# A change to a kernel

A Trainium2 kernel in raw Bass. Each change is traced through the code before it is run; then its result is given, and at the end why.

## The inputs

From the reference program:

~~~python
D_MODEL = 2048
BATCH = 1
SEQ = 256
DEPTH = 1
HG_HEADS = 8
HG_KDIM = 128
HG_VDIM = 128
HG_QF = HG_HEADS * HG_KDIM
HG_WIDTH = HG_HEADS * HG_VDIM
HG_CHUNK = 64
AT_HEADS = 16
AT_KV_HEADS = 2
AT_HEAD_DIM = 64
AT_GROUP = AT_HEADS // AT_KV_HEADS
AT_WIDTH = AT_HEADS * AT_HEAD_DIM
AT_KV_WIDTH = AT_KV_HEADS * AT_HEAD_DIM
WINDOW = 128
BLOCK = 128
D_FF = 4 * D_MODEL
EPS = 1e-6
SPLIT_SIZES = (HG_QF, HG_QF, HG_WIDTH, HG_WIDTH, AT_WIDTH, AT_KV_WIDTH, AT_KV_WIDTH, D_MODEL, D_MODEL)
D_IN = sum(SPLIT_SIZES)
N_DIFF_HEADS = 8
DIFF_QK_DIM = 64
DIFF_V_DIM = 2 * DIFF_QK_DIM
N_DSA_HEADS = 8
DSA_HEAD_DIM = 128
N_IDX_HEADS = 16
IDX_DIM = 64
INDEX_TOPK = 256
D_FF_2 = ((8 * D_MODEL // 3 + 255) // 256) * 256
ROPE_THETA = 500000.0
ROPE_FRACTION = 4
Q_BLOCK = 128
ADA_CHUNKS = 6
RMS_EPS = 1e-6
DIFF_Q = N_DIFF_HEADS * 2 * DIFF_QK_DIM
DIFF_K = N_DIFF_HEADS * 2 * DIFF_QK_DIM
DIFF_V = N_DIFF_HEADS * DIFF_V_DIM
DSA_Q = N_DSA_HEADS * DSA_HEAD_DIM
IDX_K = IDX_DIM
def setup_inputs(seed=0):
    out = dict(first_inputs(seed))
    for name, value in second_inputs(seed + 1).items():
        if name != "x":
            out[name + "_2"] = value
    return out
def setup_inputs(seed=0):
    import zlib
    import numpy as np
    out = dict(_drawn_inputs(seed))
    spreads = {}
    factors = {'q_norm': 3.48,
     'k_norm': 3.366,
     'sinks': 6.792,
     'g_attn_pre_2': 3.259,
     'g_attn_post_2': 4.676,
     'g_ffn_pre_2': 3.479,
     'g_ffn_post_2': 4.841,
     'lambda_q1_2': 64.0,
     'lambda_k1_2': 200.0,
     'lambda_q2_2': 4.103,
     'g_diff_sub_2': 5.543}
    for name, (base, spread) in spreads.items():
        noise = np.random.default_rng([zlib.crc32(name.encode()), seed]).standard_normal(out[name].shape)
        drawn = base * np.exp(spread * noise) if base else spread * noise
        out[name] = __import__('jax').numpy.asarray(drawn.astype(out[name].dtype))
    for name, factor in factors.items():
        out[name] = (out[name] * factor).astype(out[name].dtype)
    return out
~~~

## The kernel

This version passes the check below. Parts that the changes do not touch are left out, as marked.

~~~python
from contextlib import ExitStack
import numpy as np
import concourse.bass as bass
from concourse import mybir
F32 = mybir.dt.float32
F32R = mybir.dt.float32r
I32 = mybir.dt.int32
ACT = mybir.ActivationFunctionType
ALU = mybir.AluOpType
AX = mybir.AxisListType
P = 128
T = 256
# ... lines 13 to 18 left out
SC = 3 * P
QT = (slice(0, P), slice(P, SC))
KEYS = (P, T)
Z_HQ, Z_HF, Z_HI, Z_HG, Z_AQ, Z_AK, Z_AV, Z_AK_RAW, Z_MIX = 0, 8, 16, 24, 32, 40, 42, 43, 32
Z_DQ, Z_DK, Z_DV, Z_SQ, Z_SK, Z_SV, Z_IQ, Z_IKW, Z_IK, Z_FF2 = 0, 8, 16, 24, 32, 33, 34, 42, 43, 32
# ... lines 24 to 29 left out
    def __init__(self, before, steps, wide=None):
# ... lines 31 to 68 left out
ADA_FOLDED, ADA_OUT, ADA_BACK, ADA_CLOSED = ({at_half + later: m for m, at_half in enumerate(ADA_FOLDS_AT)}
# ... lines 70 to 74 left out
def build(nc, x, norm_mix, w_in, lb_logits, hg_norm, q_norm, k_norm, sinks, w_hg_out, w_at_out,
# ... lines 76 to 84 left out
    with ctx:
# ... lines 86 to 176 left out
        tok = at("tok", [P, 2, 2, P], F32, 172)
# ... lines 178 to 184 left out
        pt1 = at("pt1", [P, 4, 3 * P], F32, 112)
        vt1 = at("vt1", [P, 2, P], F32, 118)
# ... lines 187 to 196 left out
        ps = ctx.enter_context(nc.psum_tensor("ps", [P, 8, 512], F32))
        sems = {}
        def sem(name):
            if name not in sems:
                sems[name] = ctx.enter_context(nc.semaphore(name))
            return sems[name]
# ... lines 203 to 217 left out
        def _(sp):
            slots = raw[:].rearrange("p s (k n) -> p s k n", k=KT_PANEL)
            def load(p, slot, parts):
                sp.wait_ge(wl_ready, 2 * p + 2)
                for n, (c0, width, src) in enumerate(parts):
# ... lines 223 to 229 left out
            def small(dst, src, signal=small_loaded):
                loads[signal] += 1
                sp.dma_start(dst, src).then_inc(signal, 16)
            def small_arrays():
# ... lines 234 to 242 left out
                for i, v in enumerate((lambda_q1_2, lambda_k1_2, lambda_q2_2, lambda_k2_2)):
# ... lines 244 to 266 left out
            for q in range(4):
                for i, w in enumerate((whg, wat)):
# ... lines 269 to 295 left out
            for i, (lay, k0) in enumerate(((L8A, 2), (L8B, 0))):
# ... lines 297 to 317 left out
            for s in range(4):
                for k in range(3):
                    load(tail + 24 + 3 * s + k, (3 * s + k) % 4,
                         [(0, 512, wd2[:, 32 + 4 * k:36 + 4 * k, 512 * s:512 * s + 512])])
            for q in range(4):
                sp.wait_ge(sem("row_updated"), 8 + q + 1)
                sp.dma_start(out[0, 0:P, 512 * q:512 * q + 512], x_back[:, 0, 512 * q:512 * q + 512]
                             ).then_inc(sem("out_stored"), 16)
            sp.wait_ge(sem("out_stored"), 128)
        def feat(i):
            return cols[:, i:i + 1]
        R_OUT, R_A, R_MIXED, R_F, R_FF = range(5)
        FILL_MIX, FILL_MIXED, FILL_FFN, FILL_A, FILL_ATT, FILL_F = range(6)
        pair_norms = ([(Z_AQ + 2 * j, 0, 2 * j, qgain) for j in range(4)]
                      + [(Z_AK, 0, 8, feat(C_KN))] + [(Z_HI + 2 * j, 1, 2 * j, feat(C_HG)) for j in range(4)]
                      + [(Z_DV + 2 * j, 1, 2 * j, gdiff) for j in range(4)])
        PN_Q, PN_HG, PN_DIFF = range(0, 4), range(4, 9), range(9, 13)
        PN_SETS = [PN_Q, PN_HG, PN_DIFF]
        ropes = ([(Z_IQ + 2 * j, 2, 0) for j in range(4)] + [(Z_SK, 1, 1), (Z_IK, 1, 0)]
                 + [(Z_SQ + 2 * j, 2, 1) for j in range(4)] + [(2 * j, 2, 0) for j in range(8)])
        ROPE_AT = dict(zip((20, 22, 28, 29, 30, 31, 36, 38, 44, 46, 51, 53, 58, 59, 66, 68, 74, 75), range(18)))
        ROLL_AT = dict(zip((18, 20, 26, 27, 28, 29, 34, 36, 42, 44, 49, 51, 56, 57, 64, 66, 72, 73), range(18)))
        def roll_rows(w):
            n, heads = (8, (0, 64)) if w == 0 else (16, (0,))
            return [(h + a, h + n - a, n) for h in heads for a in (0, n)]
        def half(m):
            return slice(64 * (m % 2), 64 * (m % 2) + 64)
        def vsems(name):
            return {s: sem(f"{name}_{s}") for s in (
                "scored", "masked", "peaked", "maxed", "expd", "weighted", "turned", "pt_ready", "mixed", "out_hi")}
# ... lines 348 to 353 stand in the diff
        DSA_UNITS = {60 + 3 * u: u for u in range(4)}
        DIFF_UNITS = {76 + 2 * u: u for u in range(8)}
        SECOND_HALVES = 88
        def narrow_tile(i, n):
            return (Z_SQ, Z_SQ + 4, Z_DQ, Z_DQ + 4, Z_DK, Z_DK + 4)[i] + n
        def bank(t, n):
            return 4 * (t % 2) + n
        @block.tensor
        def _(pe):
            def step(p, dp, t, dt, tiles, rhs, panels=4, split=None, after={}):
                pe.wait_ge(tile_summed, 4 * (t + dt) + 4)
                last = len(tiles) - 1
                for h in range(2 * panels):
                    slot = (2 * p + h) % WH_SLOTS
                    if split is not None:
                        pe.wait_ge(split[0], split[1] + 2 * h + 2)
                    pe.wait_ge(wl_ready, 2 * (p + dp) + h + 9)
                    for n, (c0, m) in enumerate(tiles):
                        b = bank(t, n)
                        for kk in range(2):
                            k = 2 * h + kk
                            w0 = 512 * kk + c0
                            nc.tensor.matmul(ps[0:m, b, :], wh[:, slot, w0:w0 + m], rhs(n, k), start=k == 0, stop=False)
                        for kk in range(2):
                            k = 2 * h + kk
                            w0 = 512 * kk + c0
                            mm = nc.tensor.matmul(ps[0:m, b, 0:T], wl[:, slot, w0:w0 + m], rhs(n, k)[:, 0:T],
                                                  start=False, stop=k == 4 * panels - 1)
                        if h == 2 * panels - 1 and n < last:
                            mm.then_inc(tile_done, 1 if n < last - 1 else 4 - last)
# ... lines 384 to 457 left out
            def pair_sums(ns, b, part=None):
                for n in part or ns:
# ... lines 460 to 466 left out
            def pair_spreads(ns, banks, part=None):
                pe.wait_ge(sem("set_inverted"), PN_SETS.index(ns) + 1)
                for i, n in enumerate(ns):
                    if part is not None and n not in part:
# ... lines 471 to 497 left out
            for j in range(4):
                first_turn(j)
            step(0, 0, 0, 0, FULL, from_hs, split=(sem("hs_lo"), 0),
                 after=dict([(h, first_turn_after(4 + h)) for h in range(4)] + [(5, vectors_turn)]))
            pe.wait_ge(sem("hs_lo"), ND)
            pe.wait_ge(sem("cols_ready"), 3)
            step(4, 0, 1, 0, FULL, from_hs)
            def normed_part(k, c0):
                return hs[:, k, c0:c0 + P]
            for s in range(2, 4):
                step(4 * s, 0, s, 0, FULL, from_hs)
            for d in range(2):
                pe.wait_ge(tile_summed, 20 + 4 * d)
                across(d, 16 + 4 * d, 4, 4 * d, normed_part)
            for s in range(6, 10):
                if s < 8:
                    pe.wait_ge(sem("v_ready"), 2 * s - 10)
                step(4 * s, 0, s - 2, 0, FULL, from_hs)
            def query_sums():
                pe.wait_ge(tile_summed, 4 * 9 + 4)
                pair_sums(PN_Q, 4)
            step(40, 0, 8, 0, FULL[:2], from_hs, after={3: query_sums})
            def hg_turn(h):
                e = h % 4
                pe.wait_ge(sem("hg_prepared"), 4 * h + 4)
                if h == 0:
                    pe.wait_ge(sem("pair_normed"), 4)
                else:
                    pe.wait_ge(sem("hg_tok"), h)
                    pe.wait_ge(sem("hg_att"), h)
                for i in range(2):
                    mm = nc.tensor.transpose(ps[:, 4, i * P:(i + 1) * P], ed[:, e, i * P:(i + 1) * P], ident[:])
                mm.then_inc(sem("hg_turned"), 1)
                for i in range(2):
                    mm = nc.tensor.matmul(ps[:, 5, i * P:(i + 1) * P], eb[:, e, i * P:(i + 1) * P],
                                          ea[:, e, i * P:(i + 1) * P], start=True, stop=True)
                mm.then_inc(sem("hg_scored"), 1)
            def hg_states(h):
                pe.wait_ge(sem("hg_tok"), h + 1)
                if h:
# ... lines 538 to 548 stand in the diff
            def hg_out(h):
                pe.wait_ge(sem("hg_att"), h + 1)
                pe.wait_ge(sem("hg_state"), 3 * (h + 1))
                if h:
                    pe.wait_ge(sem("hg_out"), h)
                o = ps[:, 7, 0:T]
                for i in range(2):
                    nc.tensor.matmul(o[:, i * P:(i + 1) * P], z[:, Z_HI + h, i * P:(i + 1) * P], att[:, h % 2, i * P:(i + 1) * P],
                                     start=True, stop=False)
                    for c in range(max(1, 2 * i), 2 * i + 2):
                        mm = nc.tensor.matmul(o[:, 64 * c:64 * c + 64], st[:, h % 2, c - 1, :],
                                              ec[:, h % 4, 64 * c:64 * c + 64], start=False, stop=c == 2 * i + 1)
                mm.then_inc(sem("hg_mixed"), 1)
            def keys_double():
                pe.wait_ge(sem("masks_loaded"), 48)
                pe.wait_ge(sem("hg_tok"), 8)
                for h in range(2):
                    mm = nc.tensor.matmul(ps[:, 4, h * T:(h + 1) * T], dup[:, h, :], z[:, Z_AK_RAW, :],
                                          start=True, stop=True)
                mm.then_inc(sem("keys_doubled"), 1)
            def values_turn():
                pe.wait_ge(sem("hg_out"), 8)
                for kt in range(2):
                    mm = nc.tensor.transpose(ps[:, 7, kt * P:(kt + 1) * P], z[:, Z_AV, kt * P:(kt + 1) * P], ident[:])
                mm.then_inc(sem("v_turned"), 1)
            def swa_scores(u):
                g, heads = unit_heads(u)
                pe.wait_ge(sem("pair_normed"), 9)
                if u:
                    pe.wait_ge(SWA["masked"], 2 * u)
                for j, m in enumerate(heads):
                    for qt in range(2):
                        mm = nc.tensor.matmul(ps[:, 4 + j, QT[qt]],
                                              z[half(m), Z_AQ + 2 * g + m // 2, qt * P:(qt + 1) * P],
                                              z[half(m), Z_AK + g // 2, 0:KEYS[qt]], start=True, stop=True)
                    mm.then_inc(SWA["scored"], 1)
            def swa_turn(u):
                pe.wait_ge(SWA["weighted"], 4 * (u + 1))
                if u:
                    pe.wait_ge(sem("swa_out_lo"), u)
                for j in range(2):
                    for i in range(3):
                        mm = nc.tensor.transpose(ps[:, 6 + j, i * P:(i + 1) * P],
                                                 smw1[:, u % 4, j, i * P:(i + 1) * P], ident[:])
                    mm.then_inc(SWA["turned"], 1)
            def swa_mix(u):
# ... lines 595 to 608 stand in the diff
                    pair_spreads(PN_Q, (4, 5, 6, 7))
                h, later = (n - 2) // 2, n % 2
                if later and 1 <= h <= 8:
                    hg_out(h - 1)
                if 0 <= h < 8:
                    if later:
                        hg_states(h)
                    else:
                        hg_turn(h)
                if n == 20:
                    keys_double()
                if n in (21, 22, 23):
                    pair_sums(PN_HG, 5, part=PN_HG[2 * n - 42:2 * n - 40])
                if n == 24:
                    values_turn()
                if n == 25:
                    pe.wait_ge(sem("v_ready"), 5)
                    pair_spreads(PN_HG, (4, 5, 6, 7), part=PN_HG[:4])
                if n == 26:
                    pair_spreads(PN_HG, (4, 5, 6, 7), part=PN_HG[4:])
                if n % 2 == 0 and (n - 28) // 2 in UNITS:
                    swa_scores((n - 28) // 2)
                if n % 2 == 0 and (n - 34) // 2 in UNITS:
                    swa_turn((n - 34) // 2)
                if n % 2 == 1 and (n - 35) // 2 in UNITS:
                    swa_mix((n - 35) // 2)
            def heads_of_first_after(n):
                return lambda: heads_of_first(n)
            for s in range(8):
                if s < 2:
# ... lines 639 to 674 left out
                across(18 + d, L4.panel + 4 * d, 4, (4, 6, 0, 2)[d], mixed_part,
                       split=(sem("hs_lo"), ND * FILL_MIXED) if d == 0 else None,
                       after={2: out_turn_after(d - 1) if d else mixed_turn_after(3)})
            def ffn_chunk(c):
                t = LF1.step + 4 * c
                for s in range(4):
                    if s < 2:
                        pe.wait_ge(across_summed, 8 * c + 4 + 4 * s)
                    if (c, s) == (0, 0):
                        pe.wait_ge(sem("hs_lo"), ND * FILL_FFN + 8)
                    if (c, s) == (0, 1):
                        pe.wait_ge(sem("rooted"), 1)
                    step(LF1.panel + 4 * s, 32 * c, t + s, 0, FULL, from_hs,
                         split=(sem("hs_lo"), ND * FILL_FFN) if (c, s) == (0, 0) else None,
                         after={1: out_turn_after(3), 4: factors_across} if (c, s) == (0, 0) else {})
                pe.wait_ge(tile_summed, 4 * (t + 4) + 4)
                for d in range(4):
                    if d == 2:
                        pe.wait_ge(tile_summed, 4 * (t + 4) + 8)
                    across(22 + 4 * c + d, LF1.panel + 32 * c + 16 + 4 * d, 4, (4, 6, 0, 2)[d], ff_part,
                           split=(sem("ff_lo"), 16 * c) if d == 0 else None, apart=4 if (c, d) == (3, 3) else 0)
            for c in range(4):
                ffn_chunk(c)
            rows_turns(0)
            def index_prepare():
                pe.wait_ge(tile_summed, 4 * L8B.step + 8)
                nc.tensor.matmul(ps[:, 7, 0:T], dup[0:64, 0, :], z[0:64, Z_IKW, :], start=True, stop=True
                                 ).then_inc(sem("keys_doubled"), 1)
                for kt in range(2):
                    nc.tensor.transpose(ps[:, 6, kt * P:(kt + 1) * P], z[:, Z_SV, kt * P:(kt + 1) * P], ident[:])
# ... lines 705 to 722 stand in the diff
                    pe.wait_ge(sem("rope_done"), 10)
                else:
                    pe.wait_ge(DSA["masked"], 2 * u)
                for j in range(2):
                    for qt in range(2):
                        mm = nc.tensor.matmul(ps[:, 4 + j, QT[qt]], z[:, Z_SQ + 2 * u + j, qt * P:(qt + 1) * P],
                                              z[:, Z_SK, 0:KEYS[qt]], start=True, stop=True)
                    mm.then_inc(DSA["scored"], 1)
            def dsa_turn(u):
                pe.wait_ge(DSA["weighted"], 4 * (u + 1))
                if u:
                    pe.wait_ge(DSA["out_hi"], u)
                for j in range(2):
                    for i in range(3):
                        mm = nc.tensor.transpose(ps[:, 6 + j, i * P:(i + 1) * P],
                                                 smw1[:, u % 4, j, i * P:(i + 1) * P], ident[:])
                    mm.then_inc(DSA["turned"], 1)
            def mix(dst, v, w):
                nc.tensor.matmul(dst[:, 0:P], v[:, 0, :], w[:, 0:P], start=True, stop=True)
                nc.tensor.matmul(dst[:, P:T], v[:, 0, :], w[:, P:2 * P], start=True, stop=False)
                return nc.tensor.matmul(dst[:, P:T], v[:, 1, :], w[:, 2 * P:3 * P], start=False, stop=True)
            def dsa_mix(u):
                pe.wait_ge(DSA["pt_ready"], 2 * (u + 1))
                for j in range(2):
                    mix(ps[:, 6, j * T:(j + 1) * T], vts, pt1[:, 2 * (u % 2) + j, :]).then_inc(DSA["mixed"], 1)
            def diff_scores(u):
                pe.wait_ge(sem("rope_done"), 16 if u < 4 else 18)
                if u:
                    pe.wait_ge(DIFF["masked"], 2 * u)
                for j in range(2):
                    for qt in range(2):
                        mm = nc.tensor.matmul(ps[:, 4 + j, QT[qt]], z[half(j), Z_DQ + u, qt * P:(qt + 1) * P],
                                              z[half(j), Z_DK + u, 0:KEYS[qt]], start=True, stop=True)
                    mm.then_inc(DIFF["scored"], 1)
            def diff_turn(u):
                pe.wait_ge(DIFF["weighted"], 4 * (u + 1))
                if u:
                    pe.wait_ge(DIFF["pt_ready"], u)
                else:
                    pe.wait_ge(DSA["out_hi"], 4)
                for i in range(3):
                    mm = nc.tensor.transpose(ps[:, 6, i * P:(i + 1) * P], smw1[:, u % 4, 0, i * P:(i + 1) * P],
                                             ident[:])
                mm.then_inc(DIFF["turned"], 1)
            def diff_mix(u):
                pe.wait_ge(DIFF["pt_ready"], u + 1)
                pe.wait_ge(sem("v_ready"), 9 if u < 4 else 11)
                if u:
                    pe.wait_ge(DIFF["out_hi"], u)
                mix(ps[:, 7, 0:T], vtd[:, :, u, :], pt1[:, u % 2, :]).then_inc(DIFF["mixed"], 1)
# ... lines 773 to 780 stand in the diff
                    dsa_turn(DSA_UNITS[n - 6])
                if n - 7 in DSA_UNITS:
                    dsa_mix(DSA_UNITS[n - 7])
                if n in DIFF_UNITS:
                    diff_scores(DIFF_UNITS[n])
                if n - 6 in DIFF_UNITS:
                    diff_turn(DIFF_UNITS[n - 6])
                if n - 7 in DIFF_UNITS:
                    diff_mix(DIFF_UNITS[n - 7])
                if n == 94:
                    pe.wait_ge(DIFF["masked"], 16)
                    pair_sums(PN_DIFF, 4, part=PN_DIFF[0:2])
                if n == 97:
                    pair_sums(PN_DIFF, 4, part=PN_DIFF[2:3])
                if n == 98:
                    pair_sums(PN_DIFF, 4, part=PN_DIFF[3:4])
                if n == 100:
                    pe.wait_ge(sem("spread_loaded"), 3)
                    pair_spreads(PN_DIFF, (5, 6, 7, 4))
            pe.wait_ge(across_summed, 36)
            step(L7.panel, 0, L7.step, 0, FULL, from_hs, split=(sem("hs_lo"), ND * FILL_A),
                 after={h: turn_after(0, 3 + h) for h in range(5)})
            step(L7.panel + 4, 0, L7.step + 1, 0, FULL, from_hs)
            step(L7.panel + 8, 0, L7.step + 2, 0, FULL[:2] + [(2 * P, 80)], from_hs)
            def narrow_step(i):
                p = L7N.panel + 4 * i
                if i == 0:
                    pe.wait_ge(tile_summed, 4 * L8B.step + 4)
                for h in range(8):
                    slot = (2 * p + h) % WH_SLOTS
                    pe.wait_ge(wl_ready, 2 * p + h + 9)
                    for n, (c0, m) in enumerate(FULL):
# ... lines 813 to 857 left out
            for c in range(3):
# ... lines 859 to 861 left out
                for s in range(steps):
# ... lines 863 to 869 left out
                    first = (c, s) == (0, 0)
                    step(up + 4 * s, 0, t + s, 0, FULL, from_hs, split=(sem("hs_lo"), ND * FILL_F) if first else None,
                         after={h: turn_after(1, 3 + h) for h in range(5)} if first else {})
# ... lines 873 to 879 left out
        def _(act):
# ... lines 881 to 912 left out
            def copy_halves(t, dt, p_end, dp, widths=(P, P, P, P)):
                last = len(widths) - 1
                for n, m in enumerate(widths):
# ... lines 916 to 957 left out
            def rows_out(a, p_end, b, dst, d):
                for r in range(2):
# ... lines 960 to 963 left out
                    nc.scalar.activation(dst[:, r, 512 * d:512 * d + 512], ps[:, b + r, :], ACT.Copy
# ... lines 965 to 1060 left out
            for s in range(6, 11):
                for h in range(8):
# ... lines 1063 to 1076 left out
                    if (s, h) == (8, 1):
                        act.wait_ge(sem("trig_made"), 6)
                        for part, cols_ in spread_in:
                            act.dma_start(part[:], k_spread[:, cols_]).then_inc(sem("spread_in"), 16)
# ... lines 1081 to 1083 left out
                    if (s, h) == (9, 4):
                        act.wait_ge(sem("spread_in"), 32)
                        for part, cols_ in spread_in:
                            nc.scalar.activation(spread[:, cols_], part[:], ACT.Copy
# ... lines 1088 to 1097 left out
            def hg_token(h):
# ... lines 1099 to 1101 left out
                nc.scalar.activation(tok[:, h % 2, :, :], ps[:, 4, 0:T].rearrange("p (a c) -> p a c", a=2),
# ... lines 1103 to 1105 left out
            def swa_exps(u):
                act.wait_ge(SWA["maxed"], u + 1)
                for j in range(2):
                    for qt in range(2):
                        p = smw1[:, u % 4, j, QT[qt]]
                        i = 2 * j + qt
                        nc.scalar.activation(p, p, ACT.Exp, bias=nmx4[:, u % 4, i:i + 1],
                                             accum_out=su4[:, u % 4, i:i + 1]).then_inc(SWA["expd"], 1)
                nc.scalar.activation(es4[:, u % 4, :], es4[:, u % 4, :], ACT.Exp).then_inc(SWA["expd"], 1)
            def swa_pt(u):
                if u >= 2:
                    act.wait_ge(SWA["mixed"], 2 * (u - 1))
                for j in range(2):
                    act.wait_ge(SWA["turned"], 2 * u + j + 1)
                    nc.scalar.activation(pt1[:, 2 * (u % 2) + j, :], ps[:, 6 + j, 0:3 * P], ACT.Copy
                                         ).then_inc(SWA["pt_ready"], 1)
            def swa_high(u):
                act.wait_ge(sem("ohg_lo"), 8)
                act.wait_ge(SWA["mixed"], 2 * (u + 1))
                nc.scalar.activation(oat[:, u, 0:T], ps[:, 6, 0:T], ACT.Copy).then_inc(SWA["out_hi"], 1)
            def heads_of_first(n):
# ... lines 1127 to 1139 left out
                if n == 24:
                    act.wait_ge(sem("v_turned"), 1)
                    nc.scalar.activation(vt1[:], ps[:, 7, 0:2 * P].rearrange("p (a c) -> p a c", a=2), ACT.Copy
# ... lines 1143 to 1235 left out
                            row_square(8 * R_A + 7, R_A, x_rows, 3, 1, across_summed, 40)
                            row_roots(R_A, 3, OTHERS)
                            hs_high(0, 0)
                            hs_high(0, 1)
                            hs_high(0, 2)
                        feed(2 * p + h + 4, 32 * c)
                        if c == 3 and d and h == 1:
                            row_squares(R_A, x_rows, d - 1, across_summed, 30 + 2 * d)
                            x_spill(d - 1)
            for c in range(4):
                hidden(c)
                down(c)
            x_spill(3)
            act.dma_start(mask[:], k_causal).then_inc(sem("masks_loaded"), 16)
            def rope_roll(r):
                t0, n, w = ropes[r]
                act.wait_ge(sem("rolled_clear"), 1)
                if r < 4:
                    act.wait_ge(tile_summed, 4 * (L7.step + r // 2) + 12)
                elif r == 4:
                    act.wait_ge(tile_summed, 4 * L8B.step + 8)
                elif r == 5:
                    act.wait_ge(sem("keys_ready"), 2)
                else:
                    act.wait_ge(sem("proj_copied"), 2 * (r - 5))
                if r >= 4:
                    act.wait_ge(sem("rope_sin"), r - 3)
                rows = roll_rows(w)
                for i, (to, frm, count) in enumerate(rows):
# ... lines 1265 to 1271 stand in the diff
            def exps(v, u):
                act.wait_ge(v["maxed"], u + 1)
                for j in range(2):
                    for qt in range(2):
                        p = smw1[:, u % 4, j, QT[qt]]
                        i = 2 * j + qt
                        nc.scalar.activation(p, p, ACT.Exp, bias=nmx4[:, u % 4, i:i + 1],
                                             accum_out=su4[:, u % 4, i:i + 1]).then_inc(v["expd"], 1)
            def dsa_pt(u):
                if u >= 2:
                    act.wait_ge(DSA["mixed"], 2 * (u - 1))
                for j in range(2):
                    act.wait_ge(DSA["turned"], 2 * u + j + 1)
                    nc.scalar.activation(pt1[:, 2 * (u % 2) + j, :], ps[:, 6 + j, 0:3 * P], ACT.Copy
                                         ).then_inc(DSA["pt_ready"], 1)
            def dsa_high(u):
                act.wait_ge(DSA["mixed"], 2 * (u + 1))
                nc.scalar.activation(z[:, Z_SQ + 2 * u:Z_SQ + 2 * u + 2, :],
                                     ps[:, 6, :].rearrange("p (a t) -> p a t", a=2), ACT.Copy
                                     ).then_inc(DSA["out_hi"], 1)
            def diff_pt(u):
                act.wait_ge(DSA["mixed"], 8)
                if u >= 2:
                    act.wait_ge(DIFF["mixed"], u - 1)
                act.wait_ge(DIFF["turned"], u + 1)
                nc.scalar.activation(pt1[:, u % 2, :], ps[:, 6, 0:3 * P], ACT.Copy).then_inc(DIFF["pt_ready"], 1)
            def diff_high(u):
                act.wait_ge(DIFF["mixed"], u + 1)
                nc.scalar.activation(z[:, Z_DV + u, :], ps[:, 7, 0:T], ACT.Copy).then_inc(DIFF["out_hi"], 1)
            def attention_high(tiles):
                for j in tiles:
                    src = z[:, (Z_SQ if j < 8 else Z_DV - 8) + j, :]
                    nc.scalar.activation(hs[:, j, 0:T], src, ACT.Copy).then_inc(sem("hs_hi"), 1)
            def heads_of_second(n):
                if n == 25:
                    keys_out(Z_IK, 1, 2, 7)
                    act.wait_ge(sem("v_turned"), 2)
                    nc.scalar.activation(vts[:], ps[:, 6, 0:2 * P].rearrange("p (a c) -> p a c", a=2), ACT.Copy
                                         ).then_inc(sem("v_ready"), 1)
                    nc.scalar.activation(iw, ps[:, 6, 2 * P:2 * P + 32].rearrange("p (a c) -> p a c", a=2), ACT.Copy,
                                         scale=1.0 / 32).then_inc(sem("v_ready"), 1)
                if n < 5:
# ... lines 1314 to 1321 stand in the diff
                                  ).then_inc(sem("row_spilled"), 16)
                if n == 88:
                    act.wait_ge(sem("row_spilled"), 16)
                    act.wait_ge(sem("hs_lo"), ND * FILL_ATT + 8)
                    act.dma_start(ga_row[:], row_spill[0:1, :].to_broadcast([P, D])).then_inc(sem("row_loaded"), 16)
                if n - 1 in DSA_UNITS:
                    exps(DSA, DSA_UNITS[n - 1])
                if n - 6 in DSA_UNITS:
                    dsa_pt(DSA_UNITS[n - 6])
                if n - 7 in DSA_UNITS:
                    dsa_high(DSA_UNITS[n - 7])
                if 81 <= n < 85:
                    act.wait_ge(DSA["out_hi"], 4)
                    act.wait_ge(half_used, 2 * (L7V.panel + 4) + n - 81 + 5)
                    attention_high((2 * n - 162, 2 * n - 161))
                if n == 86:
                    act.wait_ge(sem("rope_sin"), 18)
                    act.dma_start(spread_in2[:], k_spread).then_inc(sem("spread_in"), 16)
                if n == 90:
                    act.wait_ge(sem("spread_in"), 48)
                    nc.scalar.activation(spread[:], spread_in2[:], ACT.Copy).then_inc(sem("spread_loaded"), 1)
                if n - 7 in DIFF_UNITS:
                    diff_high(DIFF_UNITS[n - 7])
                if n - 1 in DIFF_UNITS:
                    exps(DIFF, DIFF_UNITS[n - 1])
                if n - 6 in DIFF_UNITS:
                    diff_pt(DIFF_UNITS[n - 6])
                if n in (88, 92, 96, 97):
                    j = (88, 92, 96, 97).index(n)
                    act.wait_ge(DIFF["out_hi"], 2 * j + 2)
# ... lines 1352 to 1478 left out
        def _(dve):
# ... lines 1480 to 1522 left out
            def total(t, dt, n, dst, m=P, inc=1):
                dve.wait_ge(half_copied, 4 * (t + dt) + n + 1)
                nc.vector.tensor_tensor(dst, ps[0:m, bank(t, n), 0:T], te[0:m, n, :], ALU.add
# ... lines 1526 to 1551 left out
            def row_add(a, p_end, b, dst, src, d, r):
# ... lines 1553 to 1557 left out
                nc.vector.tensor_tensor(dst[:, r, c], src[:, r, c], ps[:, b + r, :], ALU.add).then_inc(across_summed, 1)
            def rows_add(a, p_end, b, dst, src, d):
                for r in range(2):
                    row_add(a, p_end, b, dst, src, d, r)
# ... lines 1562 to 1573 left out
            FILLS = [(R_A, x_rows, a_rows, a1, mod[:, 0:ND], FILL_A), (R_F, x_back, f_rows, a2, mod[:, 48:48 + ND], FILL_F)]
            def rows_normed(f, q, r):
                i, src, dst, _, _, _ = FILLS[f]
                c = slice(512 * q, 512 * q + 512)
                nc.vector.tensor_scalar(dst[:, r, c], src[:, r, c], row_root[i][:, r:r + 1], None, ALU.mult
# ... lines 1579 to 1614 left out
            def pair_scale(ns, banks, part=None):
                for i, n in enumerate(ns):
                    if part is not None and n not in part:
# ... lines 1618 to 1721 left out
            def hg_shift(lo, n):
                b = slice(lo % 4, lo % 4 + n)
                cb = chunked(cum[:, lo:lo + n, :])
                for dst, at_ in ((ea, 31), (ed, 63)):
                    nc.vector.tensor_tensor(chunked(dst[:, b, :]), cb,
# ... lines 1727 to 1733 left out
            def hg_products(h):
                for dst, src in ((ed, Z_HF), (eb, Z_HF), (ea, Z_HQ), (ec, Z_HQ)):
                    if dst is ec:
                        dve.wait_ge(sem("hg_decay"), max(1, h - 2))
                    nc.vector.tensor_tensor(dst[:, h % 4, :], dst[:, h % 4, :], z[:, src + h, :], ALU.mult
# ... lines 1739 to 1752 left out
                        dve.wait_ge(sem("hg_func"), 3)
                        k8 = z[:, Z_HF:Z_HF + 8, :]
                        nc.vector.tensor_scalar(k8, k8, -1.0, 1.0, ALU.mult, ALU.add).then_inc(sem("hg_key"), 1)
                        dve.wait_ge(sem("masks_loaded"), 48)
                    if s == 7 and h in (3, 4, 5, 6):
                        for j in (2 * h - 6, 2 * h - 5):
                            nc.vector.tensor_tensor_scan(cum[:, j, :], scan1[:], cum[:, j, :], 0.0, ALU.mult, ALU.add
                                                         ).then_inc(sem("hg_cum"), 1)
                    if (s, h) == (7, 7):
                        dve.wait_ge(sem("hg_cum"), 8)
                        hg_shift(0, 4)
                    if (s, h) == (8, 2):
                        nc.vector.memset(att[:], 0.0).then_inc(sem("att_cleared"), 1)
                        hg_decay(0, 4, 4)
                        dve.wait_ge(sem("hg_key"), 1)
                    if s == 8 and h in (3, 4, 5, 6):
                        hg_products(h - 3)
                    if (s, h) == (9, 0):
                        link(nc.vector.memset(factors[:].bitcast(F32), 0.0))
                    if (s, h) == (10, 4):
                        pair_invert(PN_Q)
                if s < 10:
                    for n in range(4):
                        total(s - 2, 0, n, z[:, 4 * s + n, :])
            def hg_mask(h):
                dve.wait_ge(sem("hg_scored"), h + 1)
                if h >= 2:
                    dve.wait_ge(sem("hg_mixed"), h - 1)
                nc.vector.copy_predicated(att[:, h % 2, :], hmask[:], ps[:, 5, 0:T]).then_inc(sem("hg_att"), 1)
# ... lines 1782 to 1788 stand in the diff
                        dve.wait_ge(sem("hg_state"), 3 * h + c)
                        ins = nc.vector.scalar_tensor_tensor(
                            out=st[:, h % 2, c, :], in0=st[:, h % 2, c - 1, :],
                            scalar=dl[:, h % 4, c:c + 1], in1=kv, op0=ALU.mult, op1=ALU.add)
                    ins.then_inc(sem("hg_state"), 1)
            def hg_store(h):
                dve.wait_ge(sem("hg_mixed"), h + 1)
                nc.vector.tensor_copy(z[:, Z_HI + h, :], ps[:, 7, 0:T]).then_inc(sem("hg_out"), 1)
            def swa_mask(u):
                g, heads = unit_heads(u)
                b = u % 4
                if u >= 4:
                    dve.wait_ge(SWA["turned"], 2 * (u - 3))
                for j, m in enumerate(heads):
                    dve.wait_ge(SWA["scored"], 2 * u + j + 1)
                    slope = float(np.float32(2.0) ** np.float32(-8.0 * (4 * g + m + 1) / 16))
                    nc.vector.scalar_tensor_tensor(out=smw1[:, b, j, :], in0=mask[:], scalar=-slope,
                                                   in1=ps[:, 4 + j, 0:SC], op0=ALU.mult, op1=ALU.add
                                                   ).then_inc(SWA["masked"], 1)
                dve.wait_ge(SWA["masked"], 2 * u + 2)
                m3, e3 = (a[:, b, :].rearrange("p (m a) -> p m a", a=2) for a in (mx4, es4))
                for qt in range(2):
                    nc.vector.tensor_reduce(m3[:, :, qt], smw1[:, b, :, QT[qt]], AX.X, ALU.max
                                            ).then_inc(SWA["peaked"], 1)
                dve.wait_ge(SWA["peaked"], 2 * u + 2)
                sk = sink_b[:, 2 * u:2 * u + 2].unsqueeze(2).to_broadcast([P, 2, 2])
                link(nc.vector.tensor_tensor(m3, m3, sk, ALU.max))
                link(nc.vector.tensor_tensor(e3, sk, m3, ALU.subtract))
                nc.vector.tensor_scalar(nmx4[:, b, :], mx4[:, b, :], -1.0, None, ALU.mult).then_inc(SWA["maxed"], 1)
            def swa_weigh(u):
                b = u % 4
                dve.wait_ge(SWA["expd"], 5 * (u + 1))
                link(nc.vector.tensor_tensor(su4[:, b, :], su4[:, b, :], es4[:, b, :], ALU.add))
                link(nc.vector.reciprocal(rs4[:, b, :], su4[:, b, :]))
                for j in range(2):
                    for qt in range(2):
                        p = smw1[:, b, j, QT[qt]]
                        i = 2 * j + qt
                        nc.vector.tensor_scalar(p, p, rs4[:, b, i:i + 1], None, ALU.mult
                                                ).then_inc(SWA["weighted"], 1)
            def swa_low(u):
                dve.wait_ge(SWA["out_hi"], u + 1)
# ... lines 1831 to 1837 left out
            def heads_of_first(n):
# ... lines 1839 to 1857 left out
                if n == 25:
                    pair_scale(PN_HG, (4, 5, 6, 7), part=PN_HG[:4])
                if n == 26:
                    pair_scale(PN_HG, (4, 5, 6, 7), part=PN_HG[4:])
# ... lines 1862 to 1959 left out
            def modulate(dst, m0, c0, one):
                link(nc.vector.scalar_tensor_tensor(out=dst, in0=mod[:, m0:m0 + ND], scalar=one,
# ... lines 1962 to 1993 left out
            def index_add(i):
                dve.wait_ge(sem("idx_relu"), i + 1)
                for qt in range(2):
                    if i:
                        dve.wait_ge(sem("idx_added"), 2 * i + qt - 1)
                    nc.vector.scalar_tensor_tensor(out=sc[:, QT[qt]], in0=rl[:, i % 4, QT[qt]],
                                                   scalar=iw[:, qt, i:i + 1], in1=sc[:, QT[qt]],
                                                   op0=ALU.mult, op1=ALU.add).then_inc(sem("idx_added"), 1)
            picked = sem("picked")
            def pick(r):
# ... lines 2004 to 2006 left out
                for find in (True, False):
                    for qt in range(2):
                        if n >= 2:
                            dve.wait_ge(picked, n - 1)
                        if find:
                            ins = nc.vector.max(m8[:, qt, :], sc[:, QT[qt]])
                        else:
                            ins = nc.vector.match_replace(sc[:, QT[qt]], m8[:, qt, :], sc[:, QT[qt]], TAKEN)
# ... lines 2015 to 2021 left out
            def mask_and_max(v, u, scale, add):
# ... lines 2023 to 2029 left out
                for qt in range(2):
                    nc.vector.tensor_reduce(m3[:, :, qt], smw1[:, b, :, QT[qt]], AX.X, ALU.max
# ... lines 2032 to 2034 left out
            def dsa_weigh(u):
# ... lines 2036 to 2038 left out
                for j in range(2):
                    for qt in range(2):
                        p = smw1[:, b, j, QT[qt]]
# ... lines 2042 to 2049 left out
            def diff_weigh(u):
# ... lines 2051 to 2054 left out
                for qt in range(2):
                    p2 = smw1[:, b, 1, QT[qt]]
                    nc.vector.tensor_scalar(p2, p2, rs4[:, b, 2 + qt:3 + qt], None, ALU.mult
                                            ).then_inc(DIFF["weighted"], 1)
                for qt in range(2):
                    p1, p2 = smw1[:, b, 0, QT[qt]], smw1[:, b, 1, QT[qt]]
# ... lines 2061 to 2106 left out
            for s in range(3):
# ... lines 2108 to 2112 left out
                if s < 2:
                    for n in range(4):
                        total(L7.step + s, 0, n, z[:, Z_IQ + 4 * s + n, :])
                else:
                    for n, (t0, m) in enumerate(((Z_SK, P), (Z_SV, P), (Z_IKW, 80))):
# ... lines 2118 to 2228 left out
def constants():
# ... lines 2230 to 2233 left out
    for w, width in enumerate((64, 128)):
# ... lines 2235 to 2244 left out
    dist = np.concatenate([(qt * P + p)[:, None] - np.arange(KEYS[qt])[None, :] for qt in range(2)], axis=1)
# ... lines 2246 to 2276 left out
~~~

## The check

Each version is built for the chip and then run in the instruction-level simulator with its race detector on. The run must end, and the outputs must be finite and agree with the reference within bounds. A version can fail by a data race, a semaphore race, a deadlock, NaN or inf, wrong values, a read of memory that it has not written, or a refusal by the build. The simulator fills memory that was never written with NaN and refuses most reads of bytes that still belong to an earlier tile.

## Change 1, to the kernel above

~~~diff
--- before.py
+++ after.py
@@ -348,6 +348,8 @@
         SWA = vsems("swa")
         UNITS = range(8)
         GATE_HALVES = 64
+        def kv_sums(c):
+            return ps[:, (6, 5, 6)[c], (0, T, P)[c]:(P, T + P, T)[c]]
         def unit_heads(u):
             return u // 2, (2 * (u % 2), 2 * (u % 2) + 1)
         DIFF, DSA = vsems("diff"), vsems("dsa")
@@ -538,11 +540,9 @@
                     pe.wait_ge(sem("hg_state"), 3 * h)
                 else:
                     pe.wait_ge(sem("v_ready"), 4)
-                for c in (0, 2, 1):
+                for c in range(3):
                     r = half(c)
-                    if c == 1:
-                        pe.wait_ge(sem("hg_kv"), 2 * h + 1)
-                    mm = nc.tensor.matmul(ps[:, 6, c * P:(c + 1) * P], tok[r, h % 2, c // 2, :],
+                    mm = nc.tensor.matmul(kv_sums(c), tok[r, h % 2, c // 2, :],
                                           z[r, Z_HI + h, c // 2 * P:c // 2 * P + P], start=True, stop=True)
                     if c:
                         mm.then_inc(sem("hg_kv"), 1)
@@ -595,14 +595,14 @@
                 g, heads = unit_heads(u)
                 pe.wait_ge(sem("v_ready"), 5)
                 pe.wait_ge(SWA["pt_ready"], 2 * (u + 1))
-                for j, m in enumerate(heads):
-                    dst = ps[half(m), 6, 0:T]
-                    v = vt1[:, :, 64 * (g // 2):64 * (g // 2) + 64]
-                    w = pt1[:, 2 * (u % 2) + j, :]
-                    nc.tensor.matmul(dst[:, 0:P], v[:, 0, :], w[:, 0:P], start=True, stop=True)
-                    nc.tensor.matmul(dst[:, P:T], v[:, 0, :], w[:, P:2 * P], start=True, stop=False)
-                    mm = nc.tensor.matmul(dst[:, P:T], v[:, 1, :], w[:, 2 * P:3 * P], start=False, stop=True)
-                    mm.then_inc(SWA["mixed"], 1)
+                v = vt1[:, :, 64 * (g // 2):64 * (g // 2) + 64]
+                for part in range(3):
+                    for j, m in enumerate(heads):
+                        dst = ps[half(m), 6, (0, P, P)[part]:(P, T, T)[part]]
+                        w = pt1[:, 2 * (u % 2) + j, part * P:(part + 1) * P]
+                        mm = nc.tensor.matmul(dst, v[:, part // 2, :], w, start=part < 2, stop=part != 1)
+                        if part == 2:
+                            mm.then_inc(SWA["mixed"], 1)
             def heads_of_first(n):
                 if n == 0:
                     pe.wait_ge(sem("spread_loaded"), 2)
@@ -705,18 +705,21 @@
                     mm = nc.tensor.transpose(ps[:, 6, 2 * P + 16 * kt:2 * P + 16 * kt + 16],
                                              z[64:80, Z_IKW, kt * P:(kt + 1) * P], ident[64:80, 64:80])
                 mm.then_inc(sem("v_turned"), 1)
-            def index_scores(i):
-                if i == 0:
+            def index_scores(f):
+                if f == 0:
                     pe.wait_ge(sem("rope_done"), 6)
                     pe.wait_ge(sem("v_ready"), 7)
                     pe.wait_ge(sem("keys_ready"), 2)
-                if i >= 4:
-                    pe.wait_ge(sem("idx_relu"), i - 3)
-                for qt in range(2):
-                    mm = nc.tensor.matmul(ps[:, 4 + i % 4, QT[qt]],
-                                          z[half(i), Z_IQ + i // 2, qt * P:(qt + 1) * P],
-                                          z[half(i), Z_IK, 0:KEYS[qt]], start=True, stop=True)
-                mm.then_inc(sem("idx_scored"), 1)
+                else:
+                    pe.wait_ge(sem("idx_relu"), 4 * f)
+                for j in range(2):
+                    for qt in range(2):
+                        for i in (4 * f + 2 * j, 4 * f + 2 * j + 1):
+                            mm = nc.tensor.matmul(ps[:, 4 + i % 4, QT[qt]],
+                                                  z[half(i), Z_IQ + i // 2, qt * P:(qt + 1) * P],
+                                                  z[half(i), Z_IK, 0:KEYS[qt]], start=True, stop=True)
+                            if qt:
+                                mm.then_inc(sem("idx_scored"), 1)
             def dsa_scores(u):
                 if u == 0:
                     pe.wait_ge(sem("idx_relu"), 16)
@@ -773,8 +776,8 @@
             def heads_of_second(n):
                 if n == 25:
                     index_prepare()
-                if 33 <= n < 49:
-                    index_scores(n - 33)
+                if n in (33, 37, 41, 45):
+                    index_scores((n - 33) // 4)
                 if n in DSA_UNITS:
                     dsa_scores(DSA_UNITS[n])
                 if n - 6 in DSA_UNITS:
@@ -1265,7 +1268,7 @@
                     act.dma_start(rolled[to:to + count, r % 4, 0:n, :], z[frm:frm + count, t0:t0 + n, :]
                                   ).then_inc(sem(f"rope_rolled{r % 4}"), 16 if i < len(rows) - 1 else 64 - 16 * i)
             def index_relu(i):
-                act.wait_ge(sem("idx_scored"), i + 1)
+                act.wait_ge(sem("idx_scored"), i // 2 * 2 + 2)
                 if i >= 4:
                     act.wait_ge(sem("idx_added"), 2 * (i - 3))
                 nc.scalar.activation(rl[:, i % 4, :], ps[:, 4 + i % 4, 0:SC], ACT.Relu).then_inc(sem("idx_relu"), 1)
@@ -1314,8 +1317,10 @@
                     hs_high(0, 3 + n)
                 if n in ROLL_AT:
                     rope_roll(ROLL_AT[n])
-                if 33 <= n < 49:
-                    index_relu(n - 33)
+                if 33 <= n < 49 and (n - 33) % 4 < 2:
+                    first = (n - 33) // 4 * 4 + (n - 33) % 4 * 2
+                    index_relu(first)
+                    index_relu(first + 1)
                 if n == 60:
                     act.wait_ge(sem("gain_ready"), 1)
                     act.dma_start(row_spill[0].rearrange("(j p) -> p j", p=P), ga, allow_slow_non_contiguous=True
@@ -1782,7 +1787,7 @@
             def hg_advance(h):
                 dve.wait_ge(sem("hg_kv"), 2 * h + 2)
                 for c in range(3):
-                    kv = ps[:, 6, c * P:(c + 1) * P]
+                    kv = kv_sums(c)
                     if c == 0:
                         ins = nc.vector.tensor_copy(st[:, h % 2, 0, :], kv)
                     else:
~~~

### Trace

1. The hunks, in order.
 - a. New helper `kv_sums(c)`: c=0 gives bank 6 columns 0:128, c=1 gives bank 5 columns 256:384, c=2 gives bank 6 columns 128:256.
 - b. `hg_states`: order 0, 1, 2 in place of 0, 2, 1; the inner wait on `hg_kv` is removed; the output is `kv_sums(c)`.
 - c. `swa_mix`: the loops become part-outer, j-inner; bank 6, `vt1`, `pt1`, `SWA["mixed"]`.
 - d. `index_scores(f)`: four heads per call, banks 4 to 7, `idx_scored`, `idx_relu`.
 - e. `heads_of_second` on TensorE: calls at n = 33, 37, 41, 45.
 - f. `index_relu`: the wait is rounded up to a pair.
 - g. ScalarE schedule: two relus at n = 33, 34, 37, 38, and so on.
 - h. `hg_advance` on VectorE: reads `kv_sums(c)`.

2. Hunks a, b and h, shapes and counts. For c=0, `half(0)` is rows 0:64 and token tile 0; c=1 is rows 64:128, tile 0; c=2 is rows 0:64, tile 1. All outputs are [128, 128] fp32 and lie within one 2 KiB bank. Increments go on c=1 and c=2, so two per head. VectorE waits `2 * h + 2`: 2 for h=0, 8 for h=3, 16 for h=7. The c=0 matmul precedes both on TensorE, and matmuls complete in program order. Writer and reader use the same helper, so each reads what the other wrote. The counts close.

3. Does removing the inner wait let two row tiles write one bank together? The Trainium skill's PSUM page states that different row tiles may not access one bank at the same time. Rows 0:64 write bank 6 (c=0, c=2); rows 64:128 write bank 5 (c=1). Within one call of `hg_states` the banks are now separate, so this hazard does not arise there.

4. What else uses bank 5 in this phase? `hg_turn(h)` writes the scores to `ps[:, 5, i * P:(i + 1) * P]`, columns 0:256, then raises `hg_scored`. VectorE's `hg_mask(h)` waits `hg_scored >= h + 1` and reads `ps[:, 5, 0:T]`, all 128 partitions, then raises `hg_att`. Is that read ordered before the c=1 matmul of `hg_states(h)`?
 - `hg_states(h)` waits `hg_tok >= h + 1`, then `hg_state >= 3 * h` for h > 0, or `v_ready >= 4` for h = 0. It has no wait for `hg_att >= h + 1`.
 - Trip h=0: at n=2, `hg_turn(0)` raises `hg_turned` and `hg_scored`. ScalarE copies bank 4 into `tok` and raises `hg_tok`; VectorE masks from bank 5. At n=3 TensorE passes on `hg_tok` 1 and `v_ready` 4, and its second matmul writes bank 5 columns 256:384. The mask on VectorE may still be reading.
 - Trip h=3: at n=9 `hg_out(2)` first waits `hg_att >= 3`, which is head 2's mask; then `hg_states(3)` waits `hg_tok >= 4` and `hg_state >= 9`, which is head 2's advance. The mask for head 3 would raise `hg_att` to 4, and nothing asks for 4.
 - Trip h=7: n=17, the same with `hg_att` 8 unrequested.

5. Could `hg_tok` carry the order? Its producer, `hg_token`, is ScalarE's copy of bank 4; its own wait lines are left out. The printed need is only the transposed data and a free `tok` slot, and no printed line shows it waiting on `hg_att`. So this first pair rests partly on those unseen lines.

6. A second pair in bank 5: `hg_advance(h)` now reads bank 5 columns 256:384 for c=1. What follows on TensorE? At n=2h+4 comes `hg_turn(h + 1)`, which writes bank 5 columns 0:256. Its waits are `hg_prepared >= 4h + 8`, `hg_tok >= h + 1` and `hg_att >= h + 1`. For h=0: `hg_tok` 1 and `hg_att` 1, both met before or independently of the advance. The advance's own signal, `hg_state` 3, is first asked for by `hg_out(0)` and `hg_states(1)` at n=5, after `hg_turn(1)` has been issued. For h=3, `hg_turn(4)` asks `hg_att >= 4` and `hg_tok >= 4`, while the advance of head 3 raises `hg_state` from 9 to 12.
 - Does `hg_att` of head h+1 imply the advance? No: `hg_mask(h)` comes before `hg_advance(h)`, since `hg_att >= h + 1` is raised by the mask that needs only the scores. `hg_prepared` for head h+1 can be produced ahead, as products exist in four slots; some of its producers lie in left-out lines.
 - Disjoint columns do not help: the Trainium skill's PSUM page states that a TensorE write and a VectorE read of one bank and quadrant at once raise a collision whichever columns they touch.
 In the old layout all three sums were in bank 6, away from the scores, and `hg_state >= 3 * h` guarded that bank. That guard no longer reaches every user of the bank.

7. Hunk c. For each j, part 0 writes columns 0:128 with start and stop, part 1 columns 128:256 with start, part 2 adds. Heads j=0 and j=1 use partitions 0:64 and 64:128, so their zero regions are distinct quadrants; the start of part 1 clears bits, not the data of part 0. `v[:, part // 2, :]` gives 0, 0, 1 and `w` gives thirds of 128, as before. `mixed` rises twice per unit, and `swa_high` waits `2 * (u + 1)`. This closes.

8. Hunks d to g. f=0: i = 0, 1 in banks 4, 5, then i = 2, 3 in banks 6, 7; alternate row halves go to different banks. Each head raises `idx_scored` once at qt=1, 16 in total. `index_relu(0)` and `(1)` wait for 2, `(14)` and `(15)` for 16. For f=1, TensorE waits `idx_relu` 4; f=3 waits 12, all previously produced. Relus at n=33, 34 cover 0..3; at n=45, 46 they cover 12..15. `idx_added` 2 for i=4 comes from `index_add(0)`, which needs relu 0 only. No cycle appears.

9. Weighing: values, counts and `index` changes hold. Bank 5 is now shared by the scores and the middle state sum, with TensorE writes against VectorE reads unordered in two places per head. The printed waits of steps 4 and 6 leave both open, on every head, in the first attention phase. A PSUM bank conflict is the forecast; the residual doubt is in the unseen waits of `hg_token` and the `hg_prepared` producers.

Verdict before the run: it fails with a data race (chance of passing: 10 in 100).

### Result

The version failed with a data race.

~~~text
PsumBankConflict: PSUM bank conflict (core 0): PE WRITE(ps) and the earlier DVE READ(ps) both use PSUM bank 5, partitions 0-31, and nothing orders them: the earlier instruction is DVE instruction #236 and engine PE is only synchronized with DVE instructions through #233.
Prior Instruction I-20493 : DVE CopyPredicated wait:S[hg_scored]>=1 out=[dt.float32@att_108_set:[[512, 128], [1, 256]]] in=[dt.int32@hmask_104_set:[[256, 128], [1, 256]], dt.float32@ps_set+2560:[[4096, 128], [1, 256]]]  update:S[hg_att]++1
Current Instruction I-2644 :  PE Matmult out=[dt.float32@ps_set+2816:[[4096, 128], [1, 128]]] in=[dt.float32@z_57_set+790528:[[12288, 64], [1, 128]], dt.float32@tok_107_set+32768:[[512, 64], [1, 128]]] start_tensor_calc=True stop_tensor_calc=True tile_size=(64, 128) tile_position=(64, 0)  update:S[hg_kv]++1
~~~

## Trying a fix

Step 4 found this: the DVE `CopyPredicated` raising `hg_att` is `hg_mask(0)`; the PE write at ps+2816 is bank 5's c=1 sum. Bank 4's reader is already awaited through `hg_tok`, so the sum moves there. Step 6's second pair needs `hg_state` before `hg_turn`.

~~~diff
--- before.py
+++ after.py
@@ -350,5 +350,5 @@
         GATE_HALVES = 64
         def kv_sums(c):
-            return ps[:, (6, 5, 6)[c], (0, T, P)[c]:(P, T + P, T)[c]]
+            return ps[:, (6, 4, 6)[c], (0, T, P)[c]:(P, T + P, T)[c]]
         def unit_heads(u):
             return u // 2, (2 * (u % 2), 2 * (u % 2) + 1)
@@ -528,4 +528,5 @@
                     pe.wait_ge(sem("hg_tok"), h)
                     pe.wait_ge(sem("hg_att"), h)
+                    pe.wait_ge(sem("hg_state"), 3 * h)
                 for i in range(2):
                     mm = nc.tensor.transpose(ps[:, 4, i * P:(i + 1) * P], ed[:, e, i * P:(i + 1) * P], ident[:])
~~~

`hg_states(h)` already waits `hg_tok >= h + 1`, so ScalarE has left bank 4 before the middle sum lands there. `hg_turn(h)` now waits for the previous head's three state updates. `hg_out(7)` waits `hg_state` 24 before `keys_double`. Row tiles stay in separate banks. The risk is a deadlock if left-out VectorE lines put `hg_mask(h)` before `hg_advance(h - 1)`; the schedule on TensorE makes the opposite order likely. Chance of passing: 84 in 100.

The patched version passed the check.

The pass confirms that the reported pair is gone and that the new wait in `hg_turn` does not deadlock; the patched version was not run on a chip. It cures the fault, though neither hunk was tested alone. That `hg_tok` follows ScalarE's copy rests on a left-out line. `3 * h` also waits for the last update, which reads bank 6; `3 * h - 1` would cover the middle sum. Keeping bank 5 and waiting for `hg_att >= h + 1` in `hg_states(h)` would mend the reported pair only; the `hg_state` wait in `hg_turn` would still be needed for the pair of step 6.

## Why change 1 failed

The Trainium skill's PSUM page gives the rule: a TensorE write and a VectorE read of one bank and quadrant at once collide even in disjoint columns, with an error and wrong data. Before the change the middle sum went to bank 6, so this write did not meet the mask's read. A chip is exposed whenever the two overlap; not run.

The trace in hindsight. The forecast was right. Step 4 decided it: for h=0 it names the mask's read, the second matmul's write and the absent `hg_att` wait, which is the printed pair. Step 5 rested on the left-out `hg_token`; the message settles that doubt, since the synchronisation reaches only #233. Step 6 errs in "the mask that needs only the scores": from h=2 `hg_mask` also waits for `hg_mixed >= h - 1`, which still does not cover the advance of head h. Its mask-before-advance order also rested on left-out lines. Step 9 errs in "leave both open, on every head": calls stop at h=7, so the advance-to-scores pair has 7 instances, heads 0 to 6. That second pair was not reported. For heads 0 to 2 the next head's products are printed ahead of the heads, so, with the mask before the advance, no printed wait covers the advance; for heads 3 to 6 `hg_prepared` rests on left-out lines. In the patched version the middle sum shares bank 4 with the transposes instead, and the `hg_state` wait in `hg_turn` orders each advance before the next head's writes there.

To carry over. When a PSUM output moves to another bank, list every access to that bank in the 32-partition quadrants the output uses, in whichever columns.
